# Rescheduling of the in-attention head-pair transposes, top-k mask building and bias scaling in a two-layer hybrid attention kernel

A Trainium2 kernel in raw Bass, reviewed for correctness before it was run.

## The reference

~~~python
import jax, jax.numpy as jnp
from jax import lax
import numpy as np
D_MODEL = 1024
BATCH = 1
SEQ = 1024
DEPTH = 2
CHUNK = 64
HEAD_DIM = 64
MIX_WIDTH = D_MODEL
H_A = 4
BAND_A = 9
REL_CLIP = 128
H_B = 4
KV_B = 2
WINDOW_B = 128
BAND_B = WINDOW_B // CHUNK
H_C = 4
DQK_C = HEAD_DIM // 2
DV_C = HEAD_DIM
H_D = 4
H_IDX = 4
D_IDX = 32
TOPK_MAX = 256
Q_BLOCK = 128
D_FF = 4 * D_MODEL
ROPE_THETA = 10000.0
LN_EPS = 1e-5
DEEPNORM_ALPHA = (2 * DEPTH) ** 0.25
DEEPNORM_BETA = (8 * DEPTH) ** -0.25
IN_SIZES = (
    H_A * HEAD_DIM, H_A * HEAD_DIM, H_A * HEAD_DIM,
    H_B * HEAD_DIM, KV_B * HEAD_DIM, KV_B * HEAD_DIM,
    H_C * 2 * DQK_C, H_C * 2 * DQK_C, H_C * DV_C,
    H_D * HEAD_DIM, HEAD_DIM, HEAD_DIM,
    H_IDX * D_IDX, D_IDX, H_IDX,
)
P_IN = sum(IN_SIZES)
kernel_name = "hybrid_chunk_causal_headgroups"
def layer_norm(x, g, b):
    xf = x.astype(jnp.float32)
    mu = jnp.mean(xf, -1, keepdims=True)
    var = jnp.mean(jnp.square(xf - mu), -1, keepdims=True)
    return ((xf - mu) * lax.rsqrt(var + LN_EPS) * g.astype(jnp.float32) + b.astype(jnp.float32)).astype(x.dtype)
def rope_tables(seq, dim):
    inv = ROPE_THETA ** (-jnp.arange(0, dim, 2, dtype=jnp.float32) / dim)
    ang = jnp.arange(seq, dtype=jnp.float32)[:, None] * inv[None, :]
    return jnp.cos(ang), jnp.sin(ang)
def rope(x, cos, sin):
    shape = (cos.shape[0],) + (1,) * (x.ndim - 3) + (cos.shape[1],)
    c = cos.reshape(shape).astype(x.dtype)
    s = sin.reshape(shape).astype(x.dtype)
    x1, x2 = jnp.split(x, 2, axis=-1)
    return jnp.concatenate([x1 * c - x2 * s, x2 * c + x1 * s], axis=-1)
def masked_softmax(s, mask):
    return jax.nn.softmax(jnp.where(mask, s.astype(jnp.float32), -jnp.inf), axis=-1)
def band_gather(xc, n_band):
    nc = xc.shape[1]
    pad = [(0, 0), (n_band - 1, 0)] + [(0, 0)] * (xc.ndim - 2)
    xp = jnp.pad(xc, pad)
    idx = jnp.arange(nc)[:, None] + jnp.arange(n_band)[None, :]
    xb = xp[:, idx]
    return xb.reshape(xb.shape[:2] + (n_band * xc.shape[2],) + xc.shape[3:])
def band_valid(nc, n_band):
    key_chunk = jnp.arange(nc)[:, None] - (n_band - 1) + jnp.arange(n_band * CHUNK)[None, :] // CHUNK
    return key_chunk >= 0
def chunked_relpos_attention(q, k, v, rel_bias):
    b, t, h, d = q.shape
    nc = t // CHUNK
    qc = q.reshape(b, nc, CHUNK, h, d)
    kb = band_gather(k.reshape(b, nc, CHUNK, h, d), BAND_A)
    vb = band_gather(v.reshape(b, nc, CHUNK, h, d), BAND_A)
    s = jnp.einsum('bnqhd,bnkhd->bnhqk', qc, kb) * (d ** -0.5)
    rel = (BAND_A - 1) * CHUNK + jnp.arange(CHUNK)[:, None] - jnp.arange(BAND_A * CHUNK)[None, :]
    bias = rel_bias[:, jnp.clip(rel, -REL_CLIP, REL_CLIP) + REL_CLIP]
    s = s.astype(jnp.float32) + bias.astype(jnp.float32)
    mask = band_valid(nc, BAND_A)[:, None, None, :]
    p = masked_softmax(s, mask).astype(v.dtype)
    o = jnp.einsum('bnhqk,bnkhd->bnqhd', p, vb)
    return o.reshape(b, t, h * d)
def sliding_window_gqa_sinks(q, k, v, sinks):
    b, t, h, d = q.shape
    kvh = k.shape[2]
    g = h // kvh
    nc = t // CHUNK
    qc = q.reshape(b, nc, CHUNK, kvh, g, d)
    kb = band_gather(k.reshape(b, nc, CHUNK, kvh, d), BAND_B)
    vb = band_gather(v.reshape(b, nc, CHUNK, kvh, d), BAND_B)
    s = jnp.einsum('bnqjgd,bnsjd->bnjgqs', qc, kb) * (d ** -0.5)
    mask = band_valid(nc, BAND_B)[:, None, None, None, :]
    s = jnp.where(mask, s.astype(jnp.float32), -jnp.inf)
    sink = jnp.broadcast_to(sinks.astype(jnp.float32).reshape(1, 1, kvh, g, 1, 1), s.shape[:-1] + (1,))
    p = jax.nn.softmax(jnp.concatenate([s, sink], axis=-1), axis=-1)[..., :-1].astype(v.dtype)
    o = jnp.einsum('bnjgqs,bnsjd->bnqjgd', p, vb)
    return o.reshape(b, t, h * d)
def differential_attention(q, k, v, lam, subln_g, lambda_init):
    b, t, h, _, dqk = q.shape
    nqb = t // Q_BLOCK
    qb = jnp.moveaxis(q.reshape(b, nqb, Q_BLOCK, h, 2, dqk), 1, 0)
    key_chunk = jnp.arange(t) // CHUNK
    def block(args):
        qblk, i = args
        s = jnp.einsum('bqhmd,bkhmd->bhmqk', qblk, k) * (dqk ** -0.5)
        q_chunk = (i * Q_BLOCK + jnp.arange(Q_BLOCK)) // CHUNK
        mask = key_chunk[None, :] <= q_chunk[:, None]
        p = masked_softmax(s, mask)
        a = (p[:, :, 0] - lam * p[:, :, 1]).astype(v.dtype)
        return jnp.einsum('bhqk,bkhd->bqhd', a, v)
    o = lax.map(block, (qb, jnp.arange(nqb)))
    o = jnp.moveaxis(o, 0, 1).reshape(b, t, h, -1)
    of = o.astype(jnp.float32)
    of = of * lax.rsqrt(jnp.mean(jnp.square(of), -1, keepdims=True) + LN_EPS)
    of = of * subln_g.astype(jnp.float32) * (1.0 - lambda_init)
    return of.astype(o.dtype).reshape(b, t, -1)
def dsa_attention(q, k, v, q_idx, k_idx, w_idx):
    b, t, h, d = q.shape
    nqb = t // Q_BLOCK
    topk = min(TOPK_MAX, t // 4)
    key_chunk = jnp.arange(t) // CHUNK
    gather = jax.vmap(lambda src, idx: src[idx])
    qb = jnp.moveaxis(q.reshape(b, nqb, Q_BLOCK, h, d), 1, 0)
    qib = jnp.moveaxis(q_idx.reshape(b, nqb, Q_BLOCK, H_IDX, D_IDX), 1, 0)
    wb = jnp.moveaxis(w_idx.reshape(b, nqb, Q_BLOCK, H_IDX), 1, 0)
    def block(args):
        qblk, qiblk, wblk, i = args
        q_chunk = (i * Q_BLOCK + jnp.arange(Q_BLOCK)) // CHUNK
        causal = key_chunk[None, :] <= q_chunk[:, None]
        dots = jnp.einsum('bqhd,bsd->bqhs', qiblk, k_idx)
        score = jnp.einsum('bqh,bqhs->bqs', wblk, jax.nn.relu(dots)).astype(jnp.float32)
        score = jnp.where(causal[None], score, -jnp.inf)
        _, sel = lax.top_k(score, topk)
        ks = gather(k, sel)
        vs = gather(v, sel)
        s = jnp.einsum('bqhd,bqkd->bhqk', qblk, ks) * (d ** -0.5)
        valid = (sel // CHUNK) <= q_chunk[None, :, None]
        p = masked_softmax(s, valid[:, None]).astype(v.dtype)
        return jnp.einsum('bhqk,bqkd->bqhd', p, vs)
    o = lax.map(block, (qb, qib, wb, jnp.arange(nqb)))
    return jnp.moveaxis(o, 0, 1).reshape(b, t, h * d)
def setup_inputs(seed: int = 0) -> dict:
    key = jax.random.key(seed)
    ks = jax.random.split(key, 11)
    f32 = jnp.float32
    return {
        "x": jax.random.normal(ks[0], (BATCH, SEQ, D_MODEL), f32),
        "w_in": jax.random.normal(ks[1], (DEPTH, D_MODEL, P_IN), f32) * D_MODEL ** -0.5,
        "rel_bias": jax.random.normal(ks[2], (DEPTH, H_A, 2 * REL_CLIP + 1), f32) * 0.1,
        "sinks": jax.random.normal(ks[3], (DEPTH, H_B), f32) * 0.5,
        "diff_lambda": jax.random.normal(ks[4], (DEPTH, 4, DQK_C), f32) * 0.1,
        "diff_subln_g": 1.0 + 0.02 * jax.random.normal(ks[5], (DEPTH, DV_C), f32),
        "w_out": jax.random.normal(ks[6], (DEPTH, MIX_WIDTH, D_MODEL), f32) * (MIX_WIDTH ** -0.5 * DEEPNORM_BETA),
        "ln_g": 1.0 + 0.02 * jax.random.normal(ks[7], (DEPTH, 2, D_MODEL), f32),
        "ln_b": 0.02 * jax.random.normal(ks[8], (DEPTH, 2, D_MODEL), f32),
        "w_up": jax.random.normal(ks[9], (DEPTH, D_MODEL, D_FF), f32) * D_MODEL ** -0.5,
        "w_down": jax.random.normal(ks[10], (DEPTH, D_FF, D_MODEL), f32) * (D_FF ** -0.5 * DEEPNORM_BETA),
    }
def reference(x, w_in, rel_bias, sinks, diff_lambda, diff_subln_g, w_out, ln_g, ln_b, w_up, w_down):
    b, t, _ = x.shape
    cos64, sin64 = rope_tables(t, HEAD_DIM)
    cos32, sin32 = rope_tables(t, DQK_C)
    offsets = np.cumsum(IN_SIZES)[:-1].tolist()
    for l in range(DEPTH):
        proj = jnp.einsum('btd,dp->btp', x, w_in[l])
        (a_q, a_k, a_v, b_q, b_k, b_v, c_q, c_k, c_v,
         d_q, d_k, d_v, i_q, i_k, i_w) = jnp.split(proj, offsets, axis=-1)
        o_a = chunked_relpos_attention(a_q.reshape(b, t, H_A, HEAD_DIM), a_k.reshape(b, t, H_A, HEAD_DIM),
                                       a_v.reshape(b, t, H_A, HEAD_DIM), rel_bias[l])
        o_b = sliding_window_gqa_sinks(rope(b_q.reshape(b, t, H_B, HEAD_DIM), cos64, sin64),
                                       rope(b_k.reshape(b, t, KV_B, HEAD_DIM), cos64, sin64),
                                       b_v.reshape(b, t, KV_B, HEAD_DIM), sinks[l])
        lambda_init = 0.8 - 0.6 * float(np.exp(-0.3 * l))
        lp = diff_lambda[l].astype(jnp.float32)
        lam = jnp.exp(jnp.sum(lp[0] * lp[1])) - jnp.exp(jnp.sum(lp[2] * lp[3])) + lambda_init
        o_c = differential_attention(rope(c_q.reshape(b, t, H_C, 2, DQK_C), cos32, sin32),
                                     rope(c_k.reshape(b, t, H_C, 2, DQK_C), cos32, sin32),
                                     c_v.reshape(b, t, H_C, DV_C), lam, diff_subln_g[l], lambda_init)
        o_d = dsa_attention(rope(d_q.reshape(b, t, H_D, HEAD_DIM), cos64, sin64),
                            rope(d_k.reshape(b, t, 1, HEAD_DIM), cos64, sin64).reshape(b, t, HEAD_DIM),
                            d_v,
                            rope(i_q.reshape(b, t, H_IDX, D_IDX), cos32, sin32),
                            rope(i_k.reshape(b, t, 1, D_IDX), cos32, sin32).reshape(b, t, D_IDX),
                            i_w * (H_IDX ** -0.5 * D_IDX ** -0.5))
        mix = jnp.concatenate([o_a, o_b, o_c, o_d], axis=-1)
        x = layer_norm(DEEPNORM_ALPHA * x + jnp.einsum('btm,md->btd', mix, w_out[l]), ln_g[l, 0], ln_b[l, 0])
        hid = jnp.square(jax.nn.relu(jnp.einsum('btd,df->btf', x, w_up[l])))
        x = layer_norm(DEEPNORM_ALPHA * x + jnp.einsum('btf,fd->btd', hid, w_down[l]), ln_g[l, 1], ln_b[l, 1])
    return x
_drawn_inputs = setup_inputs
def setup_inputs(seed=0):
    import zlib
    import numpy as np
    out = dict(_drawn_inputs(seed))
    spreads = {}
    factors = {'rel_bias': 32.944, 'sinks': 8.0, 'diff_lambda': 6.775, 'diff_subln_g': 8.0}
    for name, (base, spread) in spreads.items():
        noise = np.random.default_rng([zlib.crc32(name.encode()), seed]).standard_normal(out[name].shape)
        drawn = base * np.exp(spread * noise) if base else spread * noise
        out[name] = __import__('jax').numpy.asarray(drawn.astype(out[name].dtype))
    for name, factor in factors.items():
        out[name] = (out[name] * factor).astype(out[name].dtype)
    return out
~~~

## The kernel before

This version passed the check below.

Parts that the change does not touch are left out, as marked.

~~~python
from contextlib import ExitStack
import numpy as np
import concourse.bass as bass
from concourse import mybir
F32 = mybir.dt.float32
F32R = mybir.dt.float32r
BF16 = mybir.dt.bfloat16
I32 = mybir.dt.int32
U8 = mybir.dt.uint8
ALU = mybir.AluOpType
ACT = mybir.ActivationFunctionType
AX_X = mybir.AxisListType.X
D_MODEL, SEQ, DEPTH, CHUNK, HD = 1024, 1024, 2, 64, 64
P = 128
TILES = SEQ // P
KT = D_MODEL // P
H = 4
D_FF = 4 * D_MODEL
BAND_A, REL_CLIP = 9, 128
TOPK = 256
H_IDX, D_IDX = 4, 32
DQK_C = 32
LN_EPS = 1e-5
ALPHA = (2 * DEPTH) ** 0.25
BIG = 1e30
W = 512
BLK = 256
A_Q, A_K, A_V = 0, 256, 512
B_Q, B_K, B_V = 768, 1024, 1152
C_Q, C_K, C_V = 1280, 1536, 1792
D_Q, D_K, D_V = 2048, 2304, 2368
I_Q, P_IN = 2432, 2596
N_ABC, N_D, N_I = D_Q, I_Q - D_Q, P_IN - I_Q
GROUPS = [(D_K, P_IN)] + [(W * j, W * j + W) for j in (3, 2, 1, 0)] + [(D_Q, D_K)]
RING = 4
RAW_RING = 3
V_ROW = H * (HD + 1)
BAND_T = 5
A_W = BAND_T * P
B_W = 2 * P
FF_CHUNKS = D_FF // W
FIRST_SEL = TOPK // P
SEL = list(range(FIRST_SEL, TILES))
SEL_N = [P * (i + 1) for i in SEL]
SEL_AT = [sum(SEL_N[:j]) for j in range(len(SEL))]
NSEL = len(SEL)
BY_DVE, BY_ACT = [4, 3, 1], [5, 2, 0]
COL = {j: c for c, j in enumerate(BY_DVE + BY_ACT)}
TAKE_AFTER = {9: 2, 17: 3, 29: 4}
TURN_AFTER = {29: 0, 30: 1}
TURN_SLAB = {1: 0, 3: 1, 4: 2, 5: 3}
PARTS = [(0, None), (1, 0), (1, 1)] + [(g, None) for g in range(2, len(GROUPS))]
SLAB_OUT = KT * len(PARTS)
SLAB_UP0 = SLAB_OUT + 2 * 2 * KT
LAST = FF_CHUNKS - 1
N_SLABS = SLAB_UP0 + 2 * KT + 2 * KT * LAST + 2 * KT
BY_SCALAR = list(range(KT + RING, 2 * KT)) + list(range(SLAB_OUT + RING, SLAB_UP0)) + list(range(N_SLABS - 2 * KT, N_SLABS))
# ... lines 58 to 86 left out
def _plan_releases():
    used, out, sums = 0, [], {}
    for start, n, name, tail in sorted(slab_runs()):
        assert start == len(out)
        for _ in range(n - len(tail)):
            used += 1
            out.append(("w_used", used))
        for events in tail:
            sums[name] = sums.get(name, 0) + events
            out.append((name, sums[name]))
    assert len(out) == N_SLABS
    return out
RELEASE = _plan_releases()
HEADS = [(kind, h) for kind in "CABD" for h in range(H)]
DV = HD
JOBS = [(hd, m) for hd in range(len(HEADS)) for m in range(2 if HEADS[hd][0] == "C" else 1)]
C_JOBS = 2 * H
SCALE = {"A": HD ** -0.5, "B": HD ** -0.5, "C": DQK_C ** -0.5, "D": HD ** -0.5}
SLOT = [0, 1, 0, 1] + [2, 0, 1] * 4
STACK_DMAS = 6
STACK_SLAB = SLAB_OUT
LAST_BANKS = (2, 3, 5, 6)
ROPE_AFTER = 9
INDEX_SLAB = 2 * KT + RING
def slot_before(hd):
    return max([g for g in range(hd) if SLOT[g] == SLOT[hd]], default=None)
def stacked_count(hd):
    return 16 * STACK_DMAS * sum(SLOT[g] == SLOT[hd] for g in range(hd + 1))
def far_queries(kind, kt):
    return min(TILES, kt + {"A": BAND_T, "B": 2}.get(kind, TILES))
def key_order(kind, half):
    if kind == "B":
        return (0, 2, 1, 3) if half == 0 else (4, 6, 3, 5, 7)
    if kind == "A" and half:
        return (4, 0, 1, 2, 3, 5, 6, 7)
    return range(4 * half + 4)
def _steps():
    for job, (hd, _) in enumerate(JOBS):
        kind = HEADS[hd][0]
        for half in range(2):
            keys = key_order(kind, half)
            for at, kt in enumerate(keys):
                yield (job, kt, max(kt, 4 * half), min(far_queries(kind, kt), 4 * half + 4), half,
                       at == 0, at == len(keys) - 1)
STEPS = list(_steps())
N_STEPS = len(STEPS)
FIRST_STEP = [min(n for n, z in enumerate(STEPS) if z[0] == j) for j in range(len(JOBS))] + [N_STEPS]
HALF_END = [n for n, z in enumerate(STEPS) if z[6]]
HALF_OF = {n: m for m, n in enumerate(HALF_END)}
LAG, TURN_LAG = 2, 5
LAST_STEPS = TURN_LAG + 1
def first_key(kind, i):
    return {"A": max(0, i - BAND_T + 1), "B": max(0, i - 1)}.get(kind, 0)
def pieces(job):
    kind = HEADS[JOBS[job][0]][0]
    for i in range(TILES):
        k0 = first_key(kind, i)
        cut = max(k0, i - 1) if kind == "A" else min(i + 1, k0 + 4)
        if k0 < cut:
            yield i, 0, k0, cut
        if cut <= i:
            yield i, 1 if k0 < cut else 0, cut, i + 1
PIECES = [list(pieces(j)) for j in range(len(JOBS))]
PIECE_BASE = [sum(len(z) for z in PIECES[:j]) for j in range(len(JOBS) + 1)]
def at_step(n):
    if n >= N_STEPS:
        return len(JOBS) - 1, n - FIRST_STEP[-2], N_STEPS - FIRST_STEP[-2]
    j = STEPS[n][0]
    return j, n - FIRST_STEP[j], FIRST_STEP[j + 1] - FIRST_STEP[j]
S_BANKS = (0, 1, 7)
def pieces_at(n):
    j, g, total = at_step(n)
    if j == 0 or j + 1 >= len(JOBS) or g >= total - 4:
        return []
    count = len(PIECES[j + 1])
    return [p for p in range(count) if p * (total - 4) // count == g]
def maxima_done_at(n):
    j, g, total = at_step(n)
    return j + 1 < len(JOBS) and g == total - 4
def max_turn_at(n):
    j, g, total = at_step(n)
    return j + 1 < len(JOBS) and g == total - 3
PAIR_AT = {1: (2, 1), 2: (5, 1), 3: (7, 1), 4: (8, 1), 5: (10, 1), 6: (11, 6), 7: (16, 1)}
SELECT_AT = {1: 0, 2: 1, 3: 2, 4: 3, 5: 4, 6: 5}
PARTS_OF = [0, 0, 0, 0, 1, 0, 1, 0]
def pair_turn_at(n):
    j, g, _ = at_step(n)
    for p, (job, first) in PAIR_AT.items():
        if job == j and 0 <= g - first < 4:
            return p, g - first
    return None
def _misc_turns():
    for j in range(4):
        yield "qk_lo", 4 * 0 + j
    yield "m_copied", 0
    for n in range(N_STEPS + LAST_STEPS):
        if pair_turn_at(n):
            p, j = pair_turn_at(n)
            yield "qk_lo", 4 * p + j
        if max_turn_at(n):
            yield "m_copied", at_step(n)[0] + 1
        if n - TURN_LAG in HALF_OF:
            yield "o_out", HALF_OF[n - TURN_LAG]
MISC = list(_misc_turns())
def misc_before(name, n):
    at_ = MISC.index((name, n))
    return MISC[at_ - 1] if at_ else None
def build(nc, x_in, w_in, bias_in, sinks_in, lam_in, subln_in, w_out, ln_g, ln_b, w_up, w_down,
          ident_in, cs64_in, cs32_in, bmask_in, lam0_in, selc_in, bias_t_in, resid, out):
    with ExitStack() as ctx:
        sem_names = """w_hi w_hi_act w_lo w_used t_ready t_hi t_lo p_ready p_out i_rope i_turned i_out
            i_ready i_relu i_acc roped qk_ready s_ready s_max m_ready m_turned m_copied m_row st_ready p_done pv_done
            o_evac o_turned o_out es_ready ones_set bias_t_loaded bias_t_ready masks_ready pool_chain pool_roped mix_done o_ready o_sum x_loaded gb_loaded ln_done u_ready u_relu u_square
            u_hi u_lo d_ready d_sum resid_saved halves stored misc_loaded bias_loaded bias_ready chain lam_exp lam_dot
            k_candidate k_counted
            qk_hi qk_lo ik_hi ik_lo i_stacked""".split()
        S = {n: ctx.enter_context(nc.semaphore(n)) for n in sem_names}
        w_loaded = [ctx.enter_context(nc.semaphore(f"w_loaded{j}")) for j in range(RAW_RING)]
        stacked = [ctx.enter_context(nc.semaphore(f"stacked{j}")) for j in range(3)]
        stacked_second = [ctx.enter_context(nc.semaphore(f"stacked_second{j}")) for j in range(2)]
        const_loaded = ctx.enter_context(nc.semaphore("const_loaded"))
        x_first = [ctx.enter_context(nc.semaphore(f"x_first{t}")) for t in range(TILES)]
        at = [nc.sbuf_base]
        def region(n):
            at[0] = -(-at[0] // 32) * 32
            at[0] += n
            return at[0] - n
        def tensor(name, shape, dtype, offset=None):
            size = int(np.prod(shape[1:])) * mybir.dt.size(dtype)
            return nc.alloc_sbuf_tensor_at(name, [P] + list(shape[1:]), dtype,
                                           offset=region(size) if offset is None else offset)
        X0 = region(4 * SEQ * TILES + 512)
        x = tensor("x", [P, TILES, D_MODEL], F32, X0)
        score_bytes = 4 * sum(SEL_N)
        scores = tensor("scores", [P, sum(SEL_N)], F32, X0)
        raw_i = tensor("raw_i", [P, TILES, N_I], F32, X0 + score_bytes)
        compared = tensor("compared", [P, 2, SEQ], U8)
        R1 = region(8 * D_MODEL * TILES)
        xhi = tensor("xhi", [P, KT, SEQ], F32R, R1)
        xlo = tensor("xlo", [P, KT, SEQ], F32R, R1 + 4 * KT * SEQ)
        mix = tensor("mix", [P, 4, TILES, W // 2], F32, R1)
        r = R1 + 4 * TILES * D_MODEL
        parts_at = r
        r += 16 * SEQ
        bias_a = tensor("bias_a", [P, H, 2 * P], F32, r)
        farmask = tensor("farmask", [P, 3 * P], BF16, r + 8 * H * P)
        r += 8 * H * P + 6 * P
        oe = [tensor(f"oe{j}", [P, W], F32, r + 4 * W * j) for j in range(2)]
        r += 8 * W
        mT = tensor("mT", [P, P], F32R, r)
        es = tensor("es", [P, 2, TILES], F32, r + 4 * P)
        r += 4 * P + 256
        probT = [tensor(f"probT{j}", [P, W], F32, r + 4 * W * j) for j in range(3)]
        probT.append(tensor("probT3", [P, W], F32))
        assert r + 12 * W <= R1 + 8 * D_MODEL * TILES
        R2 = region(4 * TILES * (N_ABC + N_D + 11))
        row = [BLK, BLK, V_ROW, BLK, BLK + 2, BLK, BLK, V_ROW]
        place = [R2 + 4 * TILES * sum(row[:b]) for b in range(9)]
        raw01 = tensor("raw01", [P, 2, TILES, BLK], F32, R2)
        raw = [raw01[:, 0], raw01[:, 1]] + [tensor(f"raw{b}", [P, TILES, row[b]], F32, place[b]) for b in range(2, 8)]
        v_a, v_c = (raw[b][:].rearrange("p t (h d) -> p t h d", d=HD + 1) for b in (2, 7))
        v_b = raw[4][:, :, P:BLK + 2].rearrange("p t (h d) -> p t h d", d=HD + 1)
        raw_d = tensor("raw_d", [P, TILES, N_D + 1], F32, place[8])
        blk_bytes = 4 * TILES * BLK
        V0 = region(16 * SEQ)
        q_parts, k_parts = ([[tensor(f"{side}_part{b}{j}", [P, SEQ], F32R, start + 4 * SEQ * (j0 + j)) for j in range(2)]
# ... lines 253 to 270 left out
        hidden = [tensor(f"hidden{j}", [P, W], F32, V0 + 4 * W * j) for j in range(4)]
        assert score_bytes + 16 * SEQ <= 4 * SEQ * TILES + 512
        stacks = [[tensor(f"stack{s_}{j}", [P, SEQ], F32R, place + 4 * SEQ * j) for j in range(4)]
                  for s_, place in enumerate((X0 + score_bytes, parts_at, place[5]))]
# ... lines 275 to 329 left out
        rsi = tensor("rsi", [P, 32], I32)
        assert at[0] <= nc.sbuf_usable_end, (at[0], nc.sbuf_usable_end)
        ps = ctx.enter_context(nc.psum_tensor("ps", [P, 8, W], F32))
        def block(c0, n, t0=0, nt=TILES):
            return raw[c0 // BLK][:, t0:t0 + nt, c0 % BLK:c0 % BLK + n]
        first = ctx.enter_context(ExitStack())
        blk = first.enter_context(nc.Block())
        @blk.sync
        def _(sp):
# ... lines 339 to 347 left out
        def _(dve):
# ... lines 349 to 359 left out
            dve.wait_ge(S["chain"], 2)
        first.close()
        for s in list(S.values()):
            nc.sync.sem_clear(s)
# ... lines 364 to 387 left out
        def _(sp):
# ... lines 389 to 393 left out
            def stack(hd):
                kind, h = HEADS[hd]
                tiles, earlier = stacks[SLOT[hd]], slot_before(hd)
                sp.wait_ge(S["qk_lo"], 4 * (hd // 2 + 1))
                if earlier is not None:
                    sp.wait_ge(S["st_ready"], FIRST_STEP[max(j for j, z in enumerate(JOBS) if z[0] == earlier) + 1])
                elif SLOT[hd] == 1:
                    sp.wait_ge(S["p_ready"], 8 * len(GROUPS))
# ... lines 402 to 411 left out
                else:
                    rk = {"A": r0, "B": HD * (h // 2), "D": 0}[kind]
                    moves = [(tiles[0], 0, qp[0], r0, HD, 0), (tiles[0], HD, qp[1], r0, HD, 0),
                             (tiles[1], 0, kp[0], rk, HD, 0), (tiles[1], HD, kp[0], rk, HD, 0),
                             (tiles[2], 0, qp[0], r0, HD, 0), (tiles[3], 0, kp[1], rk, HD, 0)]
                assert len(moves) == STACK_DMAS * (1 + (kind == "C"))
                for dst, to, src, row, n, m in moves:
                    sp.dma_start(dst[to:to + n, :].bitcast(F32), src[row:row + n, :].bitcast(F32)
# ... lines 420 to 441 left out
        def _(pool):
# ... lines 443 to 461 left out
            def beside_attention():
# ... lines 463 to 489 left out
                for slot, hd in ((0, 2), (1, 3)):
                    pool.wait_ge(S["st_ready"], FIRST_STEP[2 * hd + 2])
                    nc.gpsimd.memset(stacks[slot][3][HD:96, :].bitcast(F32), 0.0).then_inc(S["ones_set"], 1)
                    pool.wait_ge(S["ones_set"], 3 + slot)
# ... lines 494 to 512 left out
        def _(pe):
# ... lines 514 to 550 left out
            def project_last(beside):
                n0, (a, b) = KT * (len(PARTS) - 1), GROUPS[-1]
                for k in range(KT):
                    j = (n0 + k) % RING
                    pe.wait_ge(S["w_lo"], n0 + k + 1)
                    for t in range(TILES):
                        if k == 0 and t % 2 == 0:
                            pe.wait_ge(S["p_out"], 8 * (len(GROUPS) - 2) + LAST_BANKS[t // 2] + 1)
                        o = ps[:, LAST_BANKS[t // 2], BLK * (t % 2):BLK * (t % 2) + BLK]
                        hi, lo = xhi[:, k, P * t:P * t + P], xlo[:, k, P * t:P * t + P]
                        mm(o, hi, whi[j][:, 0:b - a], start=(k == 0 and t % 2 == 0), stop=False)
                        mm(o, hi, wlo[j][:, 0:b - a], start=False, stop=False)
                        last = mm(o, lo, whi[j][:, 0:b - a], start=False, stop=(k == KT - 1 and t % 2 == 1))
                        if k == KT - 1 and t % 2 == 1:
                            last.then_inc(S["p_ready"], 2)
                    if k < KT - 1:
                        last.then_inc(S["w_used"], 1)
                    beside(k)
            def project(part, beside=lambda k, m: None):
                g, half = PARTS[part]
                def free(bank):
                    if half == 0:
                        pe.wait_ge(S["p_out"], bank + 1)
                    elif half == 1:
                        pe.wait_ge(S["p_out"], 8 + bank - 4 + 1)
                    elif g == 2 and bank < 4:
                        pe.wait_ge(S["i_relu"], NSEL * H_IDX)
                    elif g == 2:
# ... lines 579 to 596 left out
            def score_index(k, h):
                if not 1 <= k <= NSEL:
                    return
                v, i = H_IDX * (k - 1) + h, SEL[k - 1]
# ... lines 601 to 620 left out
            def turn_qk(p, j):
                kind, h = HEADS[2 * p]
                q = {"A": A_Q, "B": B_Q, "C": C_Q, "D": 0}[kind] + HD * h
                k = {"A": A_K + HD * h, "B": B_K, "C": C_K + HD * h, "D": D_K - D_Q}[kind]
                if j == 0 and p and kind != "A":
                    pe.wait_ge(S["pool_roped"], "CBD".index(kind) + 1)
                misc_wait("qk_lo", 4 * p + j)
# ... lines 628 to 632 left out
            def score(job, p):
# ... lines 634 to 643 left out
                o = ps[:, S_BANKS[s_ % 3], 0:P * (kb - ka)]
                masked = kb == i + 1 and (kind == "C" or (kind == "D" and i < FIRST_SEL))
                at_q, at_k = slice(P * i, P * i + P), slice(P * ka, P * kb)
                tiles = stacks[SLOT[hd]]
                if kind == "C":
                    q, k = tiles[2 * m:2 * m + 2]
                    last = mm(o, q[0:3 * DQK_C, at_q], k[0:3 * DQK_C, at_k], start=True, stop=not masked)
                else:
                    mm(o, tiles[0][:, at_q], tiles[1][:, at_k], start=True, stop=False)
                    last = mm(o, tiles[2][0:96, at_q], tiles[3][0:96, at_k], start=False, stop=not masked)
                if masked:
                    n = P * (kb - ka)
# ... lines 656 to 661 left out
            def score_t(n):
                job, kt, a, b, _, _, _ = STEPS[n]
                hd, m = JOBS[job]
                kind, h = HEADS[hd]
                if n == FIRST_STEP[job]:
                    pe.wait_ge(S["m_row"], 16 * (job + 1))
                    if kind == "C":
# ... lines 669 to 683 left out
                else:
                    mm(o, tiles[1][:, at_k], tiles[0][:, at_q], start=True, stop=False)
                    last = mm(o, tiles[3][0:97, at_k], tiles[2][0:97, at_q], start=False,
                              stop=kind == "A" and a > kt + 1 and b <= kt + BAND_T - 1)
                if kind == "A":
                    end = min(b, kt + 2)
# ... lines 690 to 696 left out
                if kind == "B":
                    last = mm(o, ident_bf[:], bmask_t[:, P * (a - kt):P * (b - kt)], start=False, stop=True)
                if kind == "C" and a == kt or kind == "D" and a == kt and kt < FIRST_SEL:
                    last = mm(to(kt, 0, CHUNK), second_half, minus_big[:], start=False,
                              stop=kind == "C" or b <= FIRST_SEL)
# ... lines 702 to 739 left out
            for n in range(N_STEPS + LAST_STEPS):
# ... lines 741 to 744 left out
                for p in pieces_at(n):
                    score(at_step(n)[0] + 1, p)
                if pair_turn_at(n):
                    turn_qk(*pair_turn_at(n))
                if max_turn_at(n):
                    turn_max(at_step(n)[0] + 1)
                if n - TURN_LAG in HALF_OF:
                    turn_out(HALF_OF[n - TURN_LAG])
            pe.wait_ge(S["mix_done"], 1)
            turn_stream(of_mix, 16)
            pe.wait_ge(S["t_lo"], 32)
            for half in range(2):
                for k in range(KT):
                    for g in range(2):
# ... lines 759 to 761 left out
                        for b in range(4):
                            t, bank = 4 * half + b, 4 * g + b
                            if k == 0 and half:
                                pe.wait_ge(S["o_sum"], bank + 1)
                            hi, lo = mhi[:, k, P * t:P * t + P], mlo[:, k, P * t:P * t + P]
# ... lines 767 to 777 left out
            def up(c, halves=(0, 1)):
                for k in range(KT):
# ... lines 780 to 782 left out
                    for f in range(4):
                        for half in halves:
                            b = 2 * f + half
                            if k == 0 and c == 1:
                                pe.wait_ge(S["u_relu"], 4 * half + f + 1)
                            if k == 0 and c > 1:
                                pe.wait_ge(S["d_sum"], 16 * (c - 2) + 8 + b + 1)
                            tok = slice(W * half, W * half + W)
# ... lines 791 to 798 left out
            def down(c):
                pe.wait_ge(S["u_lo"], 8 * (c + 1))
                for half in range(2):
                    for f in range(4):
# ... lines 803 to 805 left out
                        for t in range(TILES):
                            if f == 0 and half == 0:
                                pe.wait_ge(S["u_relu"], 8 * (c + 1) + t + 1)
                            elif f == 0:
# ... lines 810 to 847 left out
        def _(act):
# ... lines 849 to 914 left out
            def take_turn(p, j):
                act.wait_ge(S["qk_ready"], 4 * p + j + 1)
                earlier = [e for e in range(p) if PARTS_OF[e] == PARTS_OF[p]]
                if j == 0 and earlier:
                    for hd in (2 * earlier[-1], 2 * earlier[-1] + 1):
                        act.wait_ge(stacked[SLOT[hd]], stacked_count(hd))
# ... lines 921 to 973 left out
            for n in range(N_STEPS + LAST_STEPS):
                if n < N_STEPS:
                    exponent(n)
                if pair_turn_at(n):
                    take_turn(*pair_turn_at(n))
                if max_turn_at(n):
                    take_max(at_step(n)[0] + 1)
                if n - LAG - 1 in HALF_OF:
                    evacuate(HALF_OF[n - LAG - 1])
            def load_norm(j):
                for dst, src in ((gain, ln_g), (shift, ln_b)):
# ... lines 985 to 998 left out
            def hidden_hi(n):
                c, f, half = hidden_place(n)
                act.wait_ge(S["u_square"], n + 1)
                nc.scalar.activation(hhi[c % 2][:, f, W * half:W * half + W], hidden[n % 4][:],
                                     ACT.Copy).then_inc(S["u_hi"], 1)
            def take_hidden(first, n):
                for m in range(first, first + n):
                    relu(m)
                    if m > first:
                        hidden_hi(m - 1)
                hidden_hi(first + n - 1)
            split_hi(xhi, 32, range(8, 16))
            take_hidden(0, 4)
# ... lines 1012 to 1021 left out
        def _(dve):
# ... lines 1023 to 1150 left out
            def select(j):
# ... lines 1152 to 1161 left out
                dve.wait_ge(S["masks_ready"], j + 1)
            def scale_bias(h):
                then(v_.tensor_scalar(bias_a[:, h], bias_a[:, h], far[:, h:h + 1], HD ** 0.5, ALU.subtract, ALU.mult))
                v_.memset(bias_a[0:CHUNK, h, 2 * P - CHUNK:2 * P], -BIG)
            def turn_bias():
                for h in range(H):
                    then(v_.tensor_scalar(bias_raw[:, h], bias_raw[:, h], far[:, h:h + 1], HD ** 0.5,
                                          ALU.subtract, ALU.mult))
                then(v_.memset(bias_raw[CHUNK:P, :, 0:CHUNK], -float(2 ** 100)))
                then(v_.tensor_copy(bias_hi[:], bias_raw[:]))
                v_.tensor_tensor(bias_lo[:], bias_raw[:], bias_hi[:].bitcast(F32), ALU.subtract
                                 ).then_inc(S["bias_t_ready"], 1)
            def largest(job, p):
                hd, m = JOBS[job]
                kind, h = HEADS[hd]
                i, c, ka, kb = PIECES[job][p]
                s_, n = PIECE_BASE[job] + p, P * (kb - ka)
                dve.wait_ge(S["s_ready"], s_ + 1)
                if s_ >= 2:
                    dve.wait_ge(S["s_max"], s_ - 1)
                if kind == "C" or (kind == "D" and i < FIRST_SEL):
                    add = zero[:, 0:1].broadcast_to((P, n))
                elif kind == "A":
                    add = bias_a[:, h, 2 * P - n:2 * P] if kb == i + 1 else farmask[:, 3 * P - n:3 * P]
                elif kind == "B":
                    add = bmask[:, B_W - n:B_W]
                else:
                    at_ = 2 * SEL_AT[i - FIRST_SEL]
                    add = selmask[:, at_ + P * ka:at_ + P * kb]
                v_.tensor_tensor_reduce(
                    out=junk[kind == "D"][:, W * (s_ % 2):W * (s_ % 2) + n], in0=ps[:, S_BANKS[s_ % 3], 0:n], in1=add, scale=-SCALE[kind],
                    scalar=nsinks[:, h:h + 1] if kind == "B" else 3e38,
                    op0=ALU.add, op1=ALU.min, accum_out=nm[:, job % 2, c, i:i + 1]).then_inc(S["s_max"], 1)
            def row_max(job):
                kind = HEADS[JOBS[job][0]][0]
                first = min([i for i, c, _, _ in PIECES[job] if c == 1], default=TILES)
                dve.wait_ge(S["s_max"], PIECE_BASE[job + 1])
                a, b = nm[:, job % 2, 0, :], nm[:, job % 2, 1, :]
                if first < TILES:
                    then(v_.tensor_tensor(a[:, first:TILES], a[:, first:TILES], b[:, first:TILES], ALU.min))
                v_.tensor_scalar(mr[:, job % 2, :], a, 1.0 / SCALE[kind], None, ALU.mult).then_inc(S["m_ready"], 1)
            def take_output(turn):
                job, half = divmod(turn, 2)
                hd, m = JOBS[job]
                kind, h = HEADS[hd]
                dve.wait_ge(S["o_turned"], turn + 1)
                o = ps[:, 4, 0:260].rearrange("p (t d) -> p t d", d=65)
                total = rinv[:].unsqueeze(2)
                if kind == "B":
                    dve.wait_ge(S["es_ready"], h + 1)
                    then(v_.tensor_tensor(total, o[:, :, HD:65], es[:, h % 2, 4 * half:4 * half + 4].unsqueeze(2), ALU.add))
                    then(v_.reciprocal(rinv[:], rinv[:]))
                else:
                    then(v_.reciprocal(total, o[:, :, HD:65]))
                if m:
                    then(v_.tensor_scalar(rinv[:], rinv[:], nlam[:, 0:1], None, ALU.mult))
                at_ = mix[:, "ABCD".index(kind), 4 * half:4 * half + 4, HD * h:HD * h + HD]
                dst = other[:] if m else at_
                v_.tensor_tensor(dst, o[:, :, 0:HD], total.broadcast_to((P, 4, HD)), ALU.mult).then_inc(S["o_out"], 1)
                if m:
                    dve.wait_ge(S["o_out"], turn + 1)
                    then(v_.tensor_tensor(at_, at_, other[:], ALU.add))
            def square_c(t0):
                o = mix[:, 2, t0:t0 + 4, :]
                then(v_.tensor_tensor(squares[:], o, o, ALU.mult))
                then(v_.tensor_reduce(ms[:, 4 * t0:4 * t0 + 16].rearrange("p (t h) -> p t h", t=4),
                                      squares[:].rearrange("p t (h d) -> p t h d", d=HD), AX_X, ALU.add))
            def norm_c(t0):
                o = mix[:, 2, t0:t0 + 4, :].rearrange("p t (h d) -> p t h d", d=HD)
                shape = (P, 4, H, HD)
                sc = rs1[:, 4 * t0:4 * t0 + 16].rearrange("p (t h) -> p t h", t=4).unsqueeze(3)
                then(v_.tensor_tensor(o, o, sc.broadcast_to(shape), ALU.mult))
                then(v_.tensor_tensor(o, o, subln[:].unsqueeze(1).unsqueeze(1).broadcast_to(shape), ALU.mult))
            def between(job):
                hd, m = JOBS[job]
                kind, h = HEADS[hd]
                if job == 0:
                    dve.wait_ge(S["bias_loaded"], 16)
                    then(v_.tensor_copy(far[:].unsqueeze(2), bias_a[:, :, 0:1]))
                if job in (1, 2):
                    scale_bias(2 * (job - 1))
                    scale_bias(2 * (job - 1) + 1)
                if job == 3:
                    dve.wait_ge(S["bias_t_loaded"], 16)
                    turn_bias()
                    then(v_.memset(farmask[:], 0.0))
                    then(v_.memset(farmask[CHUNK:P, 0:CHUNK], -BIG))
                if job in SELECT_AT:
                    select(SELECT_AT[job])
                if job == 8:
                    square_c(0)
                    square_c(4)
                if job == 10:
                    then(v_.tensor_scalar(ms[:], ms[:], 1.0 / HD, LN_EPS, ALU.mult, ALU.add))
                    rsqrt(ms[:], 32, rs1[:], rs2[:], rsi)
                if job in (16, 17):
                    norm_c(4 * (job - 16))
            for j in range(len(TURN_AFTER), 4):
                take_lo(0, j)
            for p in range(len(PIECES[0])):
                largest(0, p)
            row_max(0)
            for p in range(len(PIECES[1])):
                largest(1, p)
            then(v_.tensor_scalar(cand[:, 3:6], cand[:, 3:6], 0x7FFFFFFF, None, ALU.bitwise_and))
            then(v_.memset(flip[:], 1))
            then(v_.tensor_tensor(cand2[:, 3:6], cand[:, 3:6], flip[:, 3:6], ALU.add))
            for j in BY_ACT:
                then_next_but_one(compare(j, cand2[:, COL[j]:COL[j] + 1].bitcast(F32), ALU.is_ge, count))
            dve.wait_ge(S["chain"], steps[0])
            then(v_.tensor_tensor(flip[:, 3:6], count[:, 3:6], rank[:, 3:6], ALU.is_ge))
            then(v_.tensor_tensor(cand[:, 3:6], cand[:, 3:6], flip[:, 3:6], ALU.add))
            then(v_.tensor_tensor(thr[:], cand[:].bitcast(F32), sgn[:], ALU.mult))
            for j in COL:
                ins = v_.tensor_scalar(seg(j), seg(j), sgn[:, COL[j]:COL[j] + 1], None, ALU.mult)
            then(ins)
            above()
            for n in range(N_STEPS + LAST_STEPS):
                for p in pieces_at(n):
                    largest(at_step(n)[0] + 1, p)
                if pair_turn_at(n):
                    take_lo(*pair_turn_at(n))
                if n - TURN_LAG in HALF_OF:
                    take_output(HALF_OF[n - TURN_LAG])
                if maxima_done_at(n):
                    row_max(at_step(n)[0] + 1)
                    between(at_step(n)[0])
            dve.wait_ge(S["o_out"], 2 * len(JOBS))
            v_.memset(flip[:], 0).then_inc(S["mix_done"], 1)
            split_lo(mlo, mhi, 16)
            dve.wait_ge(S["x_loaded"], 16)
            def statistics(t, col):
                v_.bn_stats(bn[:, t, col, :], x[:, t, W * col:W * col + W]).then_inc(S["halves"], 1)
            def sum_out(half):
                for n in range(8 * half, 8 * half + 8):
                    g, t = n // 4 % 2, 4 * half + n % 4
                    dve.wait_ge(S["o_ready"], n + 1)
                    xs = x[:, t, W * g:W * g + W]
                    v_.scalar_tensor_tensor(out=xs, in0=xs, scalar=ALPHA, in1=ps[:, n % 8, :],
                                            op0=ALU.mult, op1=ALU.add).then_inc(S["o_sum"], 1)
                    if n > 8 * half:
                        dve.wait_ge(S["o_sum"], n)
                        statistics(4 * half + (n - 1) % 4, (n - 1) // 4 % 2)
                dve.wait_ge(S["o_sum"], 8 * half + 8)
                statistics(4 * half + 3, 1)
            def norm(t0, halves):
                dve.wait_ge(S["halves"], halves)
                for t in range(t0, t0 + 4):
                    ins = v_.bn_aggr(mv[:, t, :], bn[:, t, :, :])
                then(ins)
                then(v_.tensor_scalar(ms[:, 0:4], mv[:, t0:t0 + 4, 1], LN_EPS, None, ALU.add))
                rsqrt(ms[:, 0:4], 4, rs1[:, 0:4], rs2[:, 0:4], rsi)
                for t in range(t0, t0 + 4):
                    xs = x[:, t, :]
                    then(v_.scalar_tensor_tensor(out=xs, in0=xs, scalar=mv[:, t, 0:1], in1=gain[:],
                                                 op0=ALU.subtract, op1=ALU.mult))
                    v_.scalar_tensor_tensor(out=xs, in0=xs, scalar=rs1[:, t - t0:t - t0 + 1], in1=shift[:],
                                            op0=ALU.mult, op1=ALU.add).then_inc(S["ln_done"], 1)
            sum_out(0)
            dve.wait_ge(S["gb_loaded"], 32)
            norm(0, 8)
            sum_out(1)
            split_lo(xlo, xhi, 32, range(8))
            norm(4, 16)
            split_lo(xlo, xhi, 32, range(8, 16))
            def square(n):
                dve.wait_ge(S["u_relu"], n + 1)
                v_.tensor_tensor(hidden[n % 4][:], hidden[n % 4][:], hidden[n % 4][:], ALU.mult
                                 ).then_inc(S["u_square"], 1)
            def hidden_lo(n):
                c, f, half = hidden_place(n)
                at_ = (slice(None), f, slice(W * half, W * half + W))
                dve.wait_ge(S["u_hi"], n + 1)
                v_.tensor_tensor(hlo[c % 2][at_], hidden[n % 4][:], hhi[c % 2][at_].bitcast(F32),
                                 ALU.subtract).then_inc(S["u_lo"], 1)
            def take_hidden(first, n):
                for m in range(first, first + n):
                    square(m)
                    if m > first:
                        hidden_lo(m - 1)
                hidden_lo(first + n - 1)
            def sum_down(first, count_):
                for n in range(first, first + count_):
                    c, col, t, bank = down_place(n)
                    dve.wait_ge(S["d_ready"], n + 1)
                    xs = x[:, t, W * col:W * col + W]
                    if c == 0:
                        ins = v_.scalar_tensor_tensor(out=xs, in0=xs, scalar=ALPHA, in1=ps[:, bank, :],
                                                      op0=ALU.mult, op1=ALU.add)
                    else:
                        ins = v_.tensor_tensor(xs, xs, ps[:, bank, :], ALU.add)
                    ins.then_inc(S["d_sum"], 1)
                    if c == LAST and n > first:
                        dve.wait_ge(S["d_sum"], n)
                        _, col, t, _ = down_place(n - 1)
                        statistics(t, col)
            take_hidden(0, 4)
            take_hidden(4, 4)
            for c in range(LAST):
                take_hidden(8 * (c + 1), 8)
                sum_down(16 * c, 16)
# ... lines 1363 to 1394 left out
def kernel(x, w_in, rel_bias, sinks, diff_lambda, diff_subln_g, w_out, ln_g, ln_b, w_up, w_down):
# ... lines 1396 to 1409 left out
    }
    arrays = {n: np.ascontiguousarray(a) for n, a in arrays.items()}
    aps = [nc.dram_tensor(n, a.shape, mybir.dt.from_np(a.dtype), kind="ExternalInput").ap()
           for n, a in arrays.items()]
    resid = nc.dram_tensor("resid", (SEQ, D_MODEL), F32).ap()
    out = nc.dram_tensor("out_x", (1, SEQ, D_MODEL), F32, kind="ExternalOutput").ap()
# ... lines 1416 to 1419 left out
~~~

## The change

The change spreads the shared PSUM bank's traffic more evenly over the attention loop. The four query/key transposes of a head pair are no longer issued on consecutive steps: a planner places them at least two steps apart and away from the steps that turn row maxima or outputs. Pair 1 starts earlier. Mask selection, bias scaling and the second job's row maximum move to jobs where the vector engine has more slack.

~~~diff
--- before.py
+++ after.py
@@ -165,17 +165,25 @@
     return j + 1 < len(JOBS) and g == total - 4
 def max_turn_at(n):
     j, g, total = at_step(n)
     return j + 1 < len(JOBS) and g == total - 3
-PAIR_AT = {1: (2, 1), 2: (5, 1), 3: (7, 1), 4: (8, 1), 5: (10, 1), 6: (11, 6), 7: (16, 1)}
-SELECT_AT = {1: 0, 2: 1, 3: 2, 4: 3, 5: 4, 6: 5}
+PAIR_AT = {1: (1, 0), 2: (5, 1), 3: (7, 1), 4: (8, 1), 5: (10, 1), 6: (11, 6), 7: (16, 1)}
+SELECT_AT = {1: 0, 2: 1, 4: 2, 5: 3, 6: 4, 9: 5}
 PARTS_OF = [0, 0, 0, 0, 1, 0, 1, 0]
+def _pair_steps():
+    out = {}
+    for p, (job, first) in PAIR_AT.items():
+        n, j, last = FIRST_STEP[job] + first, 0, -2
+        while j < 4:
+            if n >= last + 2 and not max_turn_at(n) and not {n - TURN_LAG, n + 1 - TURN_LAG} & set(HALF_OF):
+                assert n not in out
+                out[n], last, j = (p, j), n, j + 1
+            n += 1
+    assert [out[n][0] for n in sorted(out)] == [p for p in PAIR_AT for _ in range(4)]
+    return out
+PAIR_STEPS = _pair_steps()
 def pair_turn_at(n):
-    j, g, _ = at_step(n)
-    for p, (job, first) in PAIR_AT.items():
-        if job == j and 0 <= g - first < 4:
-            return p, g - first
-    return None
+    return PAIR_STEPS.get(n)
 def _misc_turns():
     for j in range(4):
         yield "qk_lo", 4 * 0 + j
     yield "m_copied", 0
@@ -1237,11 +1245,11 @@
                 kind, h = HEADS[hd]
                 if job == 0:
                     dve.wait_ge(S["bias_loaded"], 16)
                     then(v_.tensor_copy(far[:].unsqueeze(2), bias_a[:, :, 0:1]))
-                if job in (1, 2):
-                    scale_bias(2 * (job - 1))
-                    scale_bias(2 * (job - 1) + 1)
+                if job in (0, 1):
+                    scale_bias(2 * job)
+                    scale_bias(2 * job + 1)
                 if job == 3:
                     dve.wait_ge(S["bias_t_loaded"], 16)
                     turn_bias()
                     then(v_.memset(farmask[:], 0.0))
@@ -1262,8 +1270,9 @@
                 largest(0, p)
             row_max(0)
             for p in range(len(PIECES[1])):
                 largest(1, p)
+            row_max(1)
             then(v_.tensor_scalar(cand[:, 3:6], cand[:, 3:6], 0x7FFFFFFF, None, ALU.bitwise_and))
             then(v_.memset(flip[:], 1))
             then(v_.tensor_tensor(cand2[:, 3:6], cand[:, 3:6], flip[:, 3:6], ALU.add))
             for j in BY_ACT:
@@ -1283,9 +1292,10 @@
                     take_lo(*pair_turn_at(n))
                 if n - TURN_LAG in HALF_OF:
                     take_output(HALF_OF[n - TURN_LAG])
                 if maxima_done_at(n):
-                    row_max(at_step(n)[0] + 1)
+                    if at_step(n)[0]:
+                        row_max(at_step(n)[0] + 1)
                     between(at_step(n)[0])
             dve.wait_ge(S["o_out"], 2 * len(JOBS))
             v_.memset(flip[:], 0).then_inc(S["mix_done"], 1)
             split_lo(mlo, mhi, 16)
~~~

## The check

The check is the build for the chip, then a run in the instruction-level simulator with its race detector on. The run must end, and the outputs must be finite and agree with the reference within bounds. The ways it can end:

A. it passes
B. a data race: two accesses to the same memory (SBUF, PSUM or DRAM) that nothing orders, a PSUM bank conflict among them
C. a semaphore race: a wait that different increments can meet, or an increment or clear that is not ordered with a wait and can change what the wait sees
D. deadlock or hang: instructions wait on each other for ever, whether the build finds the cycle, the simulator stops, or the run times out
E. NaN or inf turns up in an output or on the way
F. wrong values: finite, but they differ from the reference by more than the check allows
G. a read of memory that was never written or still holds another tile's data, or an access out of bounds
H. the build refuses the kernel: no space, an operand or instruction that the hardware rules do not allow, or a check of the builder such as low-precision accumulation
I. the chip stops the program with an error

## The review, before the run

**Job and step map.** C heads are jobs 0–7, A 8–11, B 12–15, D 16–19. C, A and D jobs have 12 steps and B jobs have 9. So `FIRST_STEP[12]` is 144, `FIRST_STEP[16]` is 180 and `FIRST_STEP[17]` is 192.

**Planner output, the least trusted place.** `_pair_steps` rejects max-turn steps, output-turn steps and the step before an output turn. In a 12-step job after the first, that removes g = 3, 4, 7, 8, 9. Its results are:
- pair 1: 12, 14, 17, 22
- pair 2: 61, 65, 70, 72
- pair 3: 85, 89, 94, 96 shifted by the same local pattern g = 1, 5, 10, 0, so exactly 85, 89, 94, 96
- pair 4: 97, 101, 106, 108
- pair 5: 121, 125, 130, 132
- pair 6: 138, 142, 144, 146
- pair 7: 181, 185, 190, 192

Both asserts hold. They check collisions and order only, and nothing checks a deadline.

**Deadline of each pair.** Pair p holds heads 2p and 2p+1. SP's `stack(hd)` begins with `sp.wait_ge(S["qk_lo"], 4 * (hd // 2 + 1))`, so it needs all four turns. PE scores the next job's pieces during the current job, starting at g = 0. The pair's last turn must therefore precede the first step of the job before its first job.
- Pair 1 (job 4): limit 36, ends 22.
- Pair 2 (job 8): limit 84, ends 72.
- Pair 3 (job 10): limit 108, ends 96.
- Pair 4 (job 12): limit 132, ends 108.
- Pair 5 (job 14): limit 153, ends 132.
- Pair 6 (job 16): limit 171, ends 146.
- Pair 7 (job 18): limit 192, ends at 192. This one fails.

**Pair 7 traced.** Output turns fall on 184 (179+5) and 188 (183+5), and the max turn is on 189. From 181 the next legal steps are 185, 190 and 192. At n = 192, `pieces_at` gives pieces 0 and 1 of job 18, since `p * 8 // 12 == 0`.

The PE loop runs `score(at_step(n)[0] + 1, p)` before `turn_qk(*pair_turn_at(n))`. `score(18, 0)` reads the stacks of head 14. Those need `qk_lo >= 32`, while only 31 increments can exist. The 32nd needs PE to reach `turn_qk(7, 3)`, which comes later in the same step.

So PE waits on SP's stack DMAs, SP waits on DVE's `take_lo(7, 3)`, DVE and ACT wait on PE. The wait inside `score` is in omitted lines, but the tiles are filled by those DMAs, so it must exist. The old placement 181–184 finished eight steps early.

**Other checks.**
- Misc bank: `_misc_turns`, PE, ACT and DVE all derive from `pair_turn_at`, in the order pair, max, output. The chain stays consistent.
- Pair 1 at step 12 overwrites parts 0. `take_turn` waits on `stacked` for heads 0 and 1. The second-map DMAs must be covered too. The old pair 2 at step 61 already overwrote parts before job 7's pieces were scored at 72, and that version passed, so an omitted line very likely waits for `stacked_second`.
- Pair 1 against Pool: `pool_roped >= 1` still guards the C data. An earlier wait only stalls PE, provided Pool's C rope needs nothing after step 12.
- `row_max(1)` now runs before the loop and is skipped at job 0, so `m_ready` still gets one increment per job in order. Before it in the layer, `mr` slot 1 is unused, and `nm` slot 1 is written only by `largest(1, p)`.
- `scale_bias` in `between(0)` follows the `bias_loaded` wait and the chained `far` copy. The first A read is in job 7.
- `SELECT_AT` keeps indices 0–5 in order, so the `masks_ready` counts hold. D pieces start in job 15. The one open point is select(5)'s scratch in job 9, which is not visible.
- Numerics and shapes are unchanged.

Chances: A 5%, B 4%, C 1%, D 86%, E 0%, F 2%, G 1%, H 1%, I 0%.

Forecast: D.

## The result

The version deadlocked.

~~~text
DeadlockException: Deadlock detected!
simulate(): machine quiescent with 6 timeline(s) still parked — deadlock:
  core 0 I-12492: parked on SemWait { wait: SyncWait { sync_type: semaphore, id: 116, ant_name: Some("qk_ready"), wait_mode: sem_ge_imm, wait_value: Some(32), wait_reg: None }, receive_overhead_ns: 8 }
  core 0 I-12494: parked on DeviceAcquire { device: Engine { engine: Activation, component: WAIT_STAGE }, role: OTHER, parts: DeviceParts { mask: 65535, mode: 0 } }
  core 0 I-14951: parked on SemWait { wait: SyncWait { sync_type: semaphore, id: 117, ant_name: Some("s_ready"), wait_mode: sem_ge_imm, wait_value: Some(209), wait_reg: None }, receive_overhead_ns: 11 }
  core 0 I-2098: parked on SemWait { wait: SyncWait { sync_type: semaphore, id: 167, ant_name: Some("w_loaded2"), wait_mode: sem_ge_imm, wait_value: Some(304), wait_reg: None }, receive_overhead_ns: 8 }
  core 0 I-6683: parked on SemWait { wait: SyncWait { sync_type: semaphore, id: 168, ant_name: Some("stacked0"), wait_mode: sem_ge_imm, wait_value: Some(576), wait_reg: None }, receive_overhead_ns: 12 }
  core 0 I-802: parked on SemWait { wait: SyncWait { sync_type: semaphore, id: 161, ant_name: Some("qk_lo"), wait_mode: sem_ge_imm, wait_value: Some(32), wait_reg: None }, receive_overhead_ns: 0 }
  Core 0: DVE waits for PE, PE waits for SP, SP waits for DVE.
  The program has branches, so an instruction said to be still to come may never run.
  Core 0: DVE is stuck at I-14951 (EventSemaphore, just before kernel.py:1199): s_ready (Sem117) is 208 and must be >= 209. PE I-4370 (Matmult, kernel.py:664) adds 1 on each pass of its loop, and PE is stuck in that loop at I-6683; 231 more instructions would add to it.
  Core 0: PE is stuck at I-6683 (EventSemaphore, just before kernel.py:660): stacked0 (Sem168) is 480 and must be >= 576. SP I-666 (DMACopy, kernel.py:427) adds 16 on each pass of its loop, and SP is stuck in that loop at I-802; 35 more instructions would add to it.
  Core 0: SP is stuck at I-802 (EventSemaphore, just before kernel.py:427): qk_lo (Sem161) is 31 and must be >= 32. DVE I-13806 (TensorTensor, kernel.py:1132) adds 1 on each pass of its loop, and DVE is stuck in that loop at I-14951; 31 more instructions would add to it.
  Core 0: ACT is stuck at I-12492 (Activation, kernel.py:932): qk_ready (Sem116) is 31 and must be >= 32. PE I-4201 (Matmult, kernel.py:639) adds 1 on each pass of its loop, and PE is stuck in that loop at I-6683; 31 more instructions would add to it.
[cut]
~~~

## The repair

A later version passed the same check. Against the failing version:

~~~diff
--- before.py
+++ after.py
@@ -160,19 +160,19 @@
         return []
     count = len(PIECES[j + 1])
     return [p for p in range(count) if p * (total - 4) // count == g]
 def maxima_done_at(n):
     j, g, total = at_step(n)
     return j + 1 < len(JOBS) and g == total - 4
 def max_turn_at(n):
     j, g, total = at_step(n)
     return j + 1 < len(JOBS) and g == total - 3
-PAIR_AT = {1: (1, 0), 2: (5, 1), 3: (7, 1), 4: (8, 1), 5: (10, 1), 6: (11, 6), 7: (16, 1)}
+PAIR_AT = {1: (1, 0), 2: (5, 1), 3: (7, 1), 4: (8, 1), 5: (10, 1), 6: (11, 6), 7: (15, 1)}
 SELECT_AT = {1: 0, 2: 1, 4: 2, 5: 3, 6: 4, 9: 5}
 PARTS_OF = [0, 0, 0, 0, 1, 0, 1, 0]
 def _pair_steps():
     out = {}
     for p, (job, first) in PAIR_AT.items():
         n, j, last = FIRST_STEP[job] + first, 0, -2
         while j < 4:
             if n >= last + 2 and not max_turn_at(n) and not {n - TURN_LAG, n + 1 - TURN_LAG} & set(HALF_OF):
                 assert n not in out
~~~

## Why

The fault is where `_pair_steps` places the fourth transpose of pair 7.

**The planner's arithmetic.** C, A and D jobs have 12 steps and B jobs have 9. So `FIRST_STEP[16]` is 180, `FIRST_STEP[17]` is 192 and `FIRST_STEP[18]` is 204. The entry `7: (16, 1)` starts the search at step 181.

The halves that matter end at 179 and 183, so output turns fall on 184 and 188, and `max_turn_at` holds at 189. The planner also rejects the step before each output turn. From 181 the accepted steps are 181, 185, 190 and 192. The old rule `0 <= g - first < 4` gave 181 to 184.

**The deadline.** Pair 7 holds heads 14 and 15. Head 14 is job 18, whose pieces are scored during job 17, from step 192. Job 18 has 12 pieces, and `p * (total - 4) // count == g` with g = 0 selects pieces 0 and 1.

**Order within step 192 and the cycle.**
- PE: `score(at_step(n)[0] + 1, p)` comes before `turn_qk(*pair_turn_at(n))`. PE stops at the earlier one, waiting for head 14's stack. `SLOT[14]` is 0 and six heads up to 14 use that slot, so `stacked_count(14)` is 16·6·6 = 576. Five are done: 480.
- SP: in `stack(14)`, `sp.wait_ge(S["qk_lo"], 4 * (hd // 2 + 1))` asks for 32 and comes before the DMAs that raise `stacked0`. Seven full pairs and three turns of pair 7 give 31.
- DVE: `largest(...)` comes before `take_lo(...)`, which gives the 32nd `qk_lo`. `PIECE_BASE[18]` is 8·12 + 4·14 + 4·8 + 2·12 = 208, so the first piece waits for `s_ready` 209, which PE's stopped `score` must give.
- ACT: `take_turn(7, 3)` waits for `qk_ready` 4·7 + 3 + 1 = 32, which PE's later `turn_qk(7, 3)` must give. It stands at 31.

This matches the tool's "DVE waits for PE, PE waits for SP, SP waits for DVE", value for value. DVE being held at `largest` is not essential. Past it, `take_lo(7, 3)` would still need the transpose that PE has not issued.

**The repair.** One entry becomes `7: (15, 1)`. `FIRST_STEP[15]` is 171. Step 172 is free, 174 and 175 are excluded, and 176 is free. Steps 177 to 179 are excluded, and 180 and 182 are free. The turns are then 172, 176, 180 and 182, the last ten steps before 192. So `qk_lo` can reach 32 before PE asks for the stack.

This cures the cycle by moving the producer ahead of its consumer. It leaves the planner without a deadline check. Its asserts cover only collisions and pair order, so another table entry could fail the same way.

The moved `row_max(1)`, `scale_bias` and `SELECT_AT` lines, and the other pairs, are unchanged by the repair. They are not the cause, since the repaired version passed.

**Not settled.** The timeline parked on `w_loaded2` at 304 is outside the cycle the tool names, and its code is left out. The wait PE stopped on is also in left-out lines and is known from the tool.

## On a chip

The same program would hang on a chip: the architecture page of the Trainium skill says each engine runs its own instruction stream and synchronises only through semaphores, and this cycle follows from the order of the code and not from timing. The page on debugging hangs lists an unsatisfiable set of semaphore waits among the causes of a hang, which there ends in an execution timeout. No chip run is shown.

## The review in hindsight

The forecast was right, and for the right reason. The deciding step was to give every pair a deadline, "The pair's last turn must therefore precede the first step of the job before its first job", and compare all seven with the planner's real output. That left only pair 7, ending at 192 against a limit of 192.

It then used the order inside the step, "The PE loop runs `score(at_step(n)[0] + 1, p)` before `turn_qk(*pair_turn_at(n))`", to turn a tie into a cycle. The predicted "only 31 increments can exist" is the value the tool printed.

It inferred the wait in the omitted lines of `score` from the DMAs that fill the tiles, and said so. The tool confirmed it as `stacked0`.

One detail was left loose: it said DVE waits on PE without naming where. In step 192 `largest` precedes `take_lo`, so DVE stops at `s_ready` 209. This does not change the verdict.

## What to carry to other kernels

When a planner replaces consecutive slots with spaced ones, work out the last slot it gives each item and compare it with the first use of that item's result. Asserts on collisions and order do not show that a deadline is met. If producer and consumer land on the same step, read the order of the calls inside that step on every engine. A wait that stands in one engine's program order ahead of an instruction of that same engine without which it cannot be met, even if the path runs through other engines, can never be met.
